# Conformer convolution weight streaming: a separate queue for the prebuilt tap matrices, a new slot plan for the pointwise weights, and matrix construction interleaved with the first FFN

A Trainium2 kernel in Tile, reviewed for correctness before it was run.

## The reference

~~~python
import math
import jax, jax.numpy as jnp
from jax import lax
import numpy as np
D_MODEL = 1024
BATCH = 1
SEQ = 512
DEPTH = 2
S5_WIDTH = D_MODEL // 2
S5_GROUP = 16
S5_GROUPS = S5_WIDTH // S5_GROUP
S5_STATE = 64
DT_MIN = 1e-3
DT_MAX = 1e-1
SB_WIDTH = D_MODEL - S5_WIDTH
SB_HEAD_DIM = 64
SB_HEADS = SB_WIDTH // SB_HEAD_DIM
SB_BLOCK = 128
EVEN_IN = S5_WIDTH + 3 * SB_WIDTH
CONV_WIDTH = D_MODEL
CONV_SIZE = 31
FFN_HIDDEN = 4 * D_MODEL
N_EVEN = (DEPTH + 1) // 2
N_ODD = DEPTH // 2
DEEPNORM_ALPHA = (2 * DEPTH) ** 0.25
DEEPNORM_BETA = (8 * DEPTH) ** -0.25
LN_EPS = 1e-5
kernel_name = "s5_stickbreak_conformer_deepnorm_hybrid"
def layer_norm(x, g, b):
    xf = x.astype(jnp.float32)
    mu = jnp.mean(xf, axis=-1, keepdims=True)
    var = jnp.mean(jnp.square(xf - mu), axis=-1, keepdims=True)
    y = (xf - mu) * lax.rsqrt(var + LN_EPS)
    return (y * g.astype(jnp.float32) + b.astype(jnp.float32)).astype(x.dtype)
def s5_mixer(u, lam_re, lam_im, log_dt, b_re, b_im, c_re, c_im, d, w_glu, b_glu):
    bsz, seq, _ = u.shape
    f32 = jnp.float32
    lam = lax.complex(jnp.minimum(lam_re.astype(f32), -1e-4), lam_im.astype(f32))
    dt = jnp.exp(log_dt.astype(f32))[:, None]
    lam_bar = jnp.exp(lam * dt)
    b_bar = ((lam_bar - 1) / lam)[..., None] * lax.complex(b_re.astype(f32), b_im.astype(f32))
    uf = u.astype(f32)
    ug = uf.reshape(bsz, seq, S5_GROUPS, S5_GROUP).astype(jnp.complex64)
    bu = jnp.einsum('blgp,gnp->blgn', ug, b_bar)
    a = jnp.broadcast_to(lam_bar, bu.shape)
    def combine(left, right):
        a_l, b_l = left
        a_r, b_r = right
        return a_r * a_l, a_r * b_l + b_r
    _, states = lax.associative_scan(combine, (a, bu), axis=1)
    c = lax.complex(c_re.astype(f32), c_im.astype(f32))
    y = jnp.real(jnp.einsum('blgn,gpn->blgp', states, c)).reshape(bsz, seq, S5_WIDTH)
    y = jax.nn.gelu(y + d.astype(f32) * uf).astype(u.dtype)
    h = y @ w_glu + b_glu
    val, gate = jnp.split(h, 2, axis=-1)
    return val * jax.nn.sigmoid(gate)
def stick_breaking_attention(q, k, v):
    bsz, seq, nh, hd = q.shape
    n_blk = seq // SB_BLOCK
    scale = hd ** -0.5
    kf = k.astype(jnp.float32)
    vf = v.astype(jnp.float32)
    key_pos = jnp.arange(seq)
    qb = q.reshape(bsz, n_blk, SB_BLOCK, nh, hd).transpose(1, 0, 2, 3, 4)
    def one_block(args):
        q_blk, blk = args
        q_pos = blk * SB_BLOCK + jnp.arange(SB_BLOCK)
        z = jnp.einsum('bqhd,bkhd->bhqk', q_blk.astype(jnp.float32), kf) * scale
        strict = key_pos[None, :] < q_pos[:, None]
        log_beta = jax.nn.log_sigmoid(z)
        log_keep = jnp.where(strict, jax.nn.log_sigmoid(-z), 0.0)
        after = lax.cumsum(log_keep, axis=3, reverse=True) - log_keep
        weights = jnp.where(strict, jnp.exp(log_beta + after), 0.0)
        return jnp.einsum('bhqk,bkhd->bqhd', weights, vf)
    out = lax.map(one_block, (qb, jnp.arange(n_blk)))
    return out.transpose(1, 0, 2, 3, 4).reshape(bsz, seq, nh * hd).astype(q.dtype)
def conformer_conv(x, w_pw1, b_pw1, w_dw, b_dw, ln_g, ln_b, w_pw2, b_pw2):
    h = x @ w_pw1 + b_pw1
    val, gate = jnp.split(h, 2, axis=-1)
    h = val * jax.nn.sigmoid(gate)
    h = lax.conv_general_dilated(
        h, w_dw[:, None, :], window_strides=(1,), padding=[(CONV_SIZE - 1, 0)],
        dimension_numbers=('NWC', 'WIO', 'NWC'), feature_group_count=CONV_WIDTH) + b_dw
    h = jax.nn.silu(layer_norm(h, ln_g, ln_b))
    return h @ w_pw2 + b_pw2
def sqrelu_mlp(x, w1, b1, w2, b2):
    return jnp.square(jax.nn.relu(x @ w1 + b1)) @ w2 + b2
def setup_inputs(seed: int = 0) -> dict:
    key = jax.random.key(seed)
    keys = jax.random.split(key, 40)
    counter = [0]
    def nk():
        k = keys[counter[0]]
        counter[0] += 1
        return k
    def nrm(shape, scale):
        return scale * jax.random.normal(nk(), shape, jnp.float32)
    D = D_MODEL
    x = nrm((BATCH, SEQ, D), 1.0)
    ln1_g = 1.0 + nrm((DEPTH, D), 0.02)
    ln1_b = nrm((DEPTH, D), 0.01)
    ln2_g = 1.0 + nrm((DEPTH, D), 0.02)
    ln2_b = nrm((DEPTH, D), 0.01)
    ffn_w1 = nrm((DEPTH, D, FFN_HIDDEN), D ** -0.5)
    ffn_b1 = nrm((DEPTH, FFN_HIDDEN), 0.01)
    ffn_w2 = nrm((DEPTH, FFN_HIDDEN, D), FFN_HIDDEN ** -0.5 * DEEPNORM_BETA)
    ffn_b2 = nrm((DEPTH, D), 0.01)
    col_scale = jnp.concatenate([jnp.ones((S5_WIDTH + 2 * SB_WIDTH,), jnp.float32),
                                 jnp.full((SB_WIDTH,), DEEPNORM_BETA, jnp.float32)])
    mix_w_in = nrm((N_EVEN, D, EVEN_IN), D ** -0.5) * col_scale
    mix_b_in = nrm((N_EVEN, EVEN_IN), 0.01)
    s5_lambda_re = -0.5 + nrm((N_EVEN, S5_GROUPS, S5_STATE), 0.01)
    s5_lambda_im = (jnp.pi * jnp.arange(S5_STATE, dtype=jnp.float32)
                    + nrm((N_EVEN, S5_GROUPS, S5_STATE), 0.01))
    s5_log_dt = jax.random.uniform(nk(), (N_EVEN, S5_GROUPS), jnp.float32,
                                   minval=math.log(DT_MIN), maxval=math.log(DT_MAX))
    s5_b_re = nrm((N_EVEN, S5_GROUPS, S5_STATE, S5_GROUP), (2 * S5_GROUP) ** -0.5)
    s5_b_im = nrm((N_EVEN, S5_GROUPS, S5_STATE, S5_GROUP), (2 * S5_GROUP) ** -0.5)
    s5_c_re = nrm((N_EVEN, S5_GROUPS, S5_GROUP, S5_STATE), (2 * S5_STATE) ** -0.5)
    s5_c_im = nrm((N_EVEN, S5_GROUPS, S5_GROUP, S5_STATE), (2 * S5_STATE) ** -0.5)
    s5_d = nrm((N_EVEN, S5_WIDTH), 1.0)
    s5_w_glu = nrm((N_EVEN, S5_WIDTH, 2 * S5_WIDTH), S5_WIDTH ** -0.5)
    s5_b_glu = nrm((N_EVEN, 2 * S5_WIDTH), 0.01)
    mix_w_out = nrm((N_EVEN, S5_WIDTH + SB_WIDTH, D), (S5_WIDTH + SB_WIDTH) ** -0.5 * DEEPNORM_BETA)
    mix_b_out = nrm((N_EVEN, D), 0.01)
    conv_w_pw1 = nrm((N_ODD, D, 2 * CONV_WIDTH), D ** -0.5)
    conv_b_pw1 = nrm((N_ODD, 2 * CONV_WIDTH), 0.01)
    conv_w_dw = nrm((N_ODD, CONV_SIZE, CONV_WIDTH), CONV_SIZE ** -0.5)
    conv_b_dw = nrm((N_ODD, CONV_WIDTH), 0.01)
    conv_ln_g = 1.0 + nrm((N_ODD, CONV_WIDTH), 0.02)
    conv_ln_b = nrm((N_ODD, CONV_WIDTH), 0.01)
    conv_w_pw2 = nrm((N_ODD, CONV_WIDTH, D), CONV_WIDTH ** -0.5 * DEEPNORM_BETA)
    conv_b_pw2 = nrm((N_ODD, D), 0.01)
    return {
        "x": x, "ln1_g": ln1_g, "ln1_b": ln1_b, "ln2_g": ln2_g, "ln2_b": ln2_b,
        "ffn_w1": ffn_w1, "ffn_b1": ffn_b1, "ffn_w2": ffn_w2, "ffn_b2": ffn_b2,
        "mix_w_in": mix_w_in, "mix_b_in": mix_b_in,
        "s5_lambda_re": s5_lambda_re, "s5_lambda_im": s5_lambda_im, "s5_log_dt": s5_log_dt,
        "s5_b_re": s5_b_re, "s5_b_im": s5_b_im, "s5_c_re": s5_c_re, "s5_c_im": s5_c_im,
        "s5_d": s5_d, "s5_w_glu": s5_w_glu, "s5_b_glu": s5_b_glu,
        "mix_w_out": mix_w_out, "mix_b_out": mix_b_out,
        "conv_w_pw1": conv_w_pw1, "conv_b_pw1": conv_b_pw1, "conv_w_dw": conv_w_dw,
        "conv_b_dw": conv_b_dw, "conv_ln_g": conv_ln_g, "conv_ln_b": conv_ln_b,
        "conv_w_pw2": conv_w_pw2, "conv_b_pw2": conv_b_pw2,
    }
def reference(x, ln1_g, ln1_b, ln2_g, ln2_b, ffn_w1, ffn_b1, ffn_w2, ffn_b2,
              mix_w_in, mix_b_in, s5_lambda_re, s5_lambda_im, s5_log_dt,
              s5_b_re, s5_b_im, s5_c_re, s5_c_im, s5_d, s5_w_glu, s5_b_glu,
              mix_w_out, mix_b_out, conv_w_pw1, conv_b_pw1, conv_w_dw, conv_b_dw,
              conv_ln_g, conv_ln_b, conv_w_pw2, conv_b_pw2):
    bsz, seq, _ = x.shape
    for layer in range(DEPTH):
        i = layer // 2
        if layer % 2 == 0:
            h = x @ mix_w_in[i] + mix_b_in[i]
            u, q, k, v = jnp.split(
                h, [S5_WIDTH, S5_WIDTH + SB_WIDTH, S5_WIDTH + 2 * SB_WIDTH], axis=-1)
            s5_out = s5_mixer(u, s5_lambda_re[i], s5_lambda_im[i], s5_log_dt[i],
                              s5_b_re[i], s5_b_im[i], s5_c_re[i], s5_c_im[i],
                              s5_d[i], s5_w_glu[i], s5_b_glu[i])
            head_shape = (bsz, seq, SB_HEADS, SB_HEAD_DIM)
            sb_out = stick_breaking_attention(q.reshape(head_shape), k.reshape(head_shape),
                                              v.reshape(head_shape))
            mix = jnp.concatenate([s5_out, sb_out], axis=-1) @ mix_w_out[i] + mix_b_out[i]
        else:
            mix = conformer_conv(x, conv_w_pw1[i], conv_b_pw1[i], conv_w_dw[i], conv_b_dw[i],
                                 conv_ln_g[i], conv_ln_b[i], conv_w_pw2[i], conv_b_pw2[i])
        x = layer_norm(DEEPNORM_ALPHA * x + mix, ln1_g[layer], ln1_b[layer])
        ffn = sqrelu_mlp(x, ffn_w1[layer], ffn_b1[layer], ffn_w2[layer], ffn_b2[layer])
        x = layer_norm(DEEPNORM_ALPHA * x + ffn, ln2_g[layer], ln2_b[layer])
    return x
_drawn_inputs = setup_inputs
def setup_inputs(seed=0):
    import zlib
    import numpy as np
    out = dict(_drawn_inputs(seed))
    spreads = {}
    factors = {'ln1_b': 3.763,
     'ln2_b': 3.84,
     'ffn_b1': 8.0,
     'ffn_b2': 6.274,
     'mix_b_in': 8.0,
     's5_lambda_re': 64.0,
     's5_lambda_im': 64.0,
     's5_log_dt': 64.0,
     's5_b_re': 64.0,
     's5_b_im': 64.0,
     's5_c_re': 64.0,
     's5_c_im': 64.0,
     's5_b_glu': 38.619,
     'mix_b_out': 7.657,
     'conv_b_pw1': 8.0,
     'conv_b_dw': 8.0,
     'conv_ln_g': 27.418,
     'conv_ln_b': 46.555,
     'conv_b_pw2': 7.878}
    for name, (base, spread) in spreads.items():
        noise = np.random.default_rng([zlib.crc32(name.encode()), seed]).standard_normal(out[name].shape)
        drawn = base * np.exp(spread * noise) if base else spread * noise
        out[name] = __import__('jax').numpy.asarray(drawn.astype(out[name].dtype))
    for name, factor in factors.items():
        out[name] = (out[name] * factor).astype(out[name].dtype)
    return out
~~~

## The kernel before

This version passed the check below.

Parts that the change does not touch are left out, as marked.

~~~python
import math
from contextlib import ExitStack
import concourse.bass as bass
import concourse.tile as tile
from concourse import mybir
from concourse.masks import make_identity
from concourse._compat import with_exitstack
F32 = mybir.dt.float32
F32R = mybir.dt.float32r
I32 = mybir.dt.int32
AF = mybir.ActivationFunctionType
ALU = mybir.AluOpType
PSUM = bass.MemoryType.PSUM
P = 128
T = 512
H = 256
D = 1024
KT = D // P
ALPHA = 4.0 ** 0.25
EPS = 1e-5
MAGIC = 12582912.0
LOG2E = 1.4426950408889634
LN2HI = 0.693359375
LN2LO = -2.12194440e-4
INV2PI = 0.15915494309189535
C1 = 6.28125
C2 = 0.0019350051879882812
C3 = 3.0199159819e-07
TWOPI = 6.2831850
GELU_C = 0.7978845608028654
GELU_A = 0.044715
CONV = 31
ON_PE = (1, 2, 3, 5, 6)
CONV_ORDER = "g0 g1 d0 g2 m1 g3 m2 g4 d4 g5 m3 g6 m5 g7 m6".split()
PE_TAPS = (10, 13)
DBUFS = 6
SHIFTS = 9
MADE_IN = ((), (0, 1), (2, 3, 4), ())
GROUP = 32
XJ = 4
LN_ON_V = "c"
FFN_BLOCKS = ((8, 8, 8, 8), (8, 8, 6, 4, 6))
LEAD = 6
AHEAD = (5, 4)
FJ = 3
BEFORE = (1, 3, 1, 2)
ATT = "sC0 sA0 sB0 sB1 wC0 wB0 sC1 wB1 vB sA1 wA0 wC1 vC wA1 vA"
MIX_BUFS = (3, 4, 1, 4, 3)
WARM = 24
QK_BUFS = (1, 1)
TABLES_FIRST = (0, 1, 2, 3)
ORDER = "q0 s0 y0 s1 y1 a0 q1 s2 y2 a1 s3 y3 q2 gelu a2 q3 glu a3".split()
class Weights:
    def __init__(self, tc, ahead):
        self.tc, self.nc, self.ahead = tc, tc.nc, ahead
        self.slots, self.units, self.raw, self.urgent, self.fence, self.hold = [], [], None, True, None, False
        self.done, self.got, self.chunk, self.ready = 0, 0, {}, {}
    def add_slots(self, pool, n):
        self.slots += [(pool, len(self.slots) + i) for i in range(n)]
    def fetch(self, i):
        key, src, nk, ncol, off, width = self.units[i]
        if key not in self.chunk:
            self.chunk[key] = self.raw.tile([P, nk, width], F32, tag="raw", name=f"raw{i}", bufs=2)
            self.nc.sync.dma_start(self.chunk[key], src)
    def prep_to(self, n):
        if self.urgent:
            with self.tc.high_priority():
                self._prep(n)
        else:
            self._prep(n)
    def _prep(self, n):
        nc = self.nc
        while self.done < min(n, len(self.units)):
            key, src, nk, ncol, off, width = self.units[self.done]
            if key[0] == "made":
                pool, s = self.slots[self.done % len(self.slots)]
                w = tuple(pool.tile([P, nk, ncol], F32R, tag=f"w{x}{s}", name=f"w{x}{self.done}", bufs=1) for x in ("hi", "lo"))
                for x, d in zip(w, src):
                    nc.gpsimd.dma_start(x.rearrange("p k n -> p (k n)")[:, : d.shape[1]], d)
                self.ready[self.done] = w
                self.done += 1
                continue
            self.fetch(self.done)
            raw = self.chunk[key][:, :, off : off + ncol]
            pool, s = self.slots[self.done % len(self.slots)]
            hi = pool.tile([P, nk, ncol], F32R, tag=f"whi{s}", name=f"whi{self.done}", bufs=1)
            lo = pool.tile([P, nk, ncol], F32R, tag=f"wlo{s}", name=f"wlo{self.done}", bufs=1)
            if key[0] == "q":
                i0 = nc.scalar.mul(hi, raw, 0.125).ins
                i1 = nc.vector.scalar_tensor_tensor(lo, raw, 0.125, hi.bitcast(F32), op0=ALU.mult, op1=ALU.subtract).ins
            else:
                i0 = nc.scalar.copy(hi, raw).ins
                i1 = nc.vector.tensor_sub(lo, raw, hi.bitcast(F32)).ins
            if self.fence:
                self.tc.add_manual_dep(i0, self.fence[0], NOSYNC, reason="behind the layer norm")
                self.tc.add_manual_dep(i1, self.fence[1], NOSYNC, reason="behind the layer norm")
            self.ready[self.done] = (hi, lo)
            self.done += 1
    def first(self):
        self._prep(1)
        self.got += 1
        return self.ready.pop(0)
    def next(self):
        self.prep_to(self.got + 1 + (0 if self.hold else self.ahead))
        r = self.ready.pop(self.got)
        self.got += 1
        return r
def units_of(name, w, k0, nk, cols, width):
    ncol = 1024 // nk
    out = []
    for c in cols:
        base = c // width * width
        src = w[k0 * P : (k0 + nk) * P, base : base + width].rearrange("(k p) n -> p k n", p=P)
        out.append(((name, k0, base), src, nk, ncol, c - base, width))
    return out
SET = {AF.Sin: "trig_and_small", AF.Exp: "natural_log_exp_and_others", AF.Ln: "natural_log_exp_and_others",
       AF.Tanh: "sigmoid_and_others", AF.Sigmoid: "sigmoid_and_others", AF.Silu: "silu_and_others",
       AF.Abs_reciprocal_sqrt: "abs_reciprocal_sqrt_and_small"}
NOSYNC = mybir.DependencyInfo(mybir.DependencyClass.NoSync, mybir.DependencyReason.DATA)
class Act:
    def __init__(self, tc):
        self.tc, self.nc, self.cur, self.load, self.run = tc, tc.nc, None, None, []
    def __call__(self, out, in_, func, **kw):
        want = SET.get(func)
        if want is None:
            return self.nc.scalar.activation(out, in_, func, **kw).ins
        if want != self.cur:
            load = self.nc.scalar.preload_act_table_set(want).ins
            for name in self.run:
                self.tc.add_manual_dep(load, name, NOSYNC, reason="table set")
            self.cur, self.load, self.run = want, load, []
        ins = self.nc.scalar.activation(out, in_, func, **kw).ins
        self.tc.add_manual_dep(ins, self.load.name, NOSYNC, reason="table set")
        self.run.append(ins.name)
@with_exitstack
def kernel_body(ctx: ExitStack, tc: tile.TileContext, a: dict, out: bass.AP):
    nc = tc.nc
    act = Act(tc)
    V, S, G, PE = nc.vector, nc.scalar, nc.gpsimd, nc.tensor
    cst = ctx.enter_context(tc.tile_pool(name="cst", bufs=1))
    pgp = ctx.enter_context(tc.tile_pool(name="pgp", bufs=1))
    def const(shape, name, dt=F32):
        return cst.tile(shape, dt, tag=name, name=name)
    def page(name, dt=F32R):
        return pgp.tile([P, T], dt, tag="pg", name=name, bufs=24)
    X = [const([P, T], f"X{j}") for j in range(KT)]
# ... lines 147 to 167 left out
    PV = const([P, nrow], "PV")
    bq8 = const([P, 4], "bq8")
    PB = const([P, 16], "PB")
    def pv(n, i):
        if n == "mix_b_in":
            return PB[:, i : i + 1]
        return PV[:, vrow[n] + i : vrow[n] + i + 1]
    def split(hi, lo, src):
        i0 = S.copy(hi, src).ins
        i1 = V.tensor_sub(lo, src, hi.bitcast(F32)).ins
        return i0.name, i1.name
    def gemm(ps, w, ksl, xs, c0, c1, start=True, stop=True):
        hi, lo = w
        n = len(xs)
        for k in range(n):
            xh, xl = xs[k]
            for i, (u, v) in enumerate(((hi, xh), (hi, xl), (lo, xh))):
                ins = PE.matmul(ps[:, c0:c1], u[:, k, ksl], v[:, c0:c1], start=start and k == 0 and i == 0,
                                stop=stop and k == n - 1 and i == 2).ins
        return ins
    wpool = ctx.enter_context(tc.tile_pool(name="mw", bufs=1))
    mix = ExitStack()
    mps = mix.enter_context(tc.tile_pool(name="mps", bufs=2, space=PSUM))
    att = mix.enter_context(tc.tile_pool(name="att", bufs=2))
    s5 = mix.enter_context(tc.tile_pool(name="s5", bufs=1))
    w_in, w_glu, w_out = a["mix_w_in"][0], a["s5_w_glu"][0], a["mix_w_out"][0]
    units = units_of("u", w_in, 0, 8, range(0, 512, 128), 128)
    for o in ORDER:
        if o[0] == "q":
            for s in range(1, 4):
                units += units_of("-qkv"[s], w_in, 0, 8, [512 * s + 128 * int(o[1])], 128)
        elif o == "glu":
            for j in range(2):
                units += units_of("glu", w_glu, 0, 4, [256 * j], 256)
                units += units_of("glu", w_glu, 0, 4, [512 + 256 * j], 256)
    units += units_of("mo", w_out, 0, 4, range(0, D, 256), 256)
    def psum(tag, name, bufs):
        return mps.tile([P, T], F32, tag=tag, name=name, bufs=bufs)
# ... lines 206 to 211 left out
    nat = s5.tile([96, P], F32, tag="nat", name="nat")
    V.memset(nat, 0.0)
    brow = s5.tile([16, P], F32, tag="brow", name="brow")
    S.dma_start(nat[0:16, :], a["s5_lambda_re"][0].rearrange("(r g) n -> r (g n)", g=2))
    S.dma_start(nat[16:32, :], a["s5_lambda_im"][0].rearrange("(r g) n -> r (g n)", g=2))
    nsm = s5.tile([96, 34], F32, tag="nsm", name="nsm")
# ... lines 218 to 222 left out
    W = Weights(tc, 2)
    W.add_slots(wpool, 3)
    W.raw, W.units = s5, units
    with tc.high_priority():
        W.fetch(0)
    xin = []
    with tc.high_priority():
        for j in range(KT):
            tag, bufs = (("spt", MIX_BUFS[3]), ("wt", MIX_BUFS[4]), ("qh", 1))[(0, 1, 0, 1, 0, 1, 0, 2)[j]]
            xt = att.tile([P, 4, P], F32, tag=tag, name=f"xin{j}", bufs=bufs)
# ... lines 233 to 235 left out
    Braw = s5.tile([P, 2, 16, 16], F32, tag="Braw", name="Braw")
    Craw = [s5.tile([P, 4, P], F32, tag="sp", name=f"Craw{i}", bufs=6) for i in range(2)]
# ... lines 238 to 243 left out
    for i in range(WARM):
        ready = PE.transpose(warm[:, :P], ident, ident).ins
    xs, w0, u0 = [], None, mm("u0")
    def u0_part(k, after):
        xh, xl = xs[k]
        for i, (u, v) in enumerate(((w0[0], xh), (w0[0], xl), (w0[1], xh))):
            ins = PE.matmul(u0, u[:, k], v, start=k == 0 and i == 0, stop=k == KT - 1 and i == 2).ins
            tc.add_manual_dep(ins, after, NOSYNC, reason="order of the first products")
            after = ins.name
        return ins
    u0_last = ready
    for j in range(KT):
        ps = (mm if j % 2 else s5ps)(f"xT{j}")
        for b in range(4):
            ins = PE.transpose(ps[:, b * P : (b + 1) * P], xin[j][:, b, :], ident).ins
            if j == 0 or j > 2:
                tc.add_manual_dep(ins, u0_last.name, NOSYNC, reason="order of the first products")
        xh, xl = page(f"x0h{j}"), page(f"x0l{j}")
        with tc.high_priority():
            W.fence = split(xh, xl, ps)
            if j == 0:
                W.fence = None
                w0 = W.first()
        S.copy(X[j], ps)
# ... lines 268 to 270 left out
        if j == 2:
            parp = zz("parp")
            ins = PE.transpose(parp[:, :96], nat, ident[:96, :96]).ins
            tc.add_manual_dep(ins, u0_last.name, NOSYNC, reason="order of the first products")
            PE.transpose(parp[:, 96:112], brow, ident[:16, :16])
            par = s5.tile([P, 96], F32, tag="par", name="par")
# ... lines 277 to 283 left out
    LR, LI, LDT, DD = par[:, 0:16], par[:, 16:32], par[:, 32:48], par[:, 64:80]
    cnt = [0]
    def small(w=16, dt=F32):
        cnt[0] += 1
        return s5.tile([P, w], dt, tag=f"sm{cnt[0]}", name=f"sm{cnt[0]}")
# ... lines 289 to 342 left out
    PW = s5.tile([P, 2, 5, 16], F32, tag="PW", name="PW")
# ... lines 344 to 347 left out
    def cmul(oR, oI, xR, xI, yR, yI, shape):
        m = [s5.tile(shape, F32, tag=f"cm{len(shape)}{i}", name="cm") for i in range(2)]
# ... lines 350 to 363 left out
    EE = s5.tile([P, 2, 4, 16], F32, tag="EE", name="EE")
# ... lines 365 to 380 left out
    cii = s5.tile([P, P], I32, tag="cii", name="cii")
    G.iota(cii, pattern=[[1, P]], base=0, channel_multiplier=0)
    cix = s5.tile([P, P], F32, tag="cix", name="cix")
# ... lines 384 to 386 left out
    def spage(name, tag="sp", bufs=6):
        return s5.tile([P, 4, P], F32, tag=tag, name=name, bufs=bufs)
# ... lines 389 to 407 left out
    Gx = s5.tile([P, 2, 4, 4, 2, 16], F32, tag="Gx", name="Gx")
    Cx = s5.tile([P, 2, 4, 5, 2, 16], F32, tag="Cx", name="Cx")
    Tx = s5.tile([P, 4, P], F32, tag="Tx", name="Tx")
    Sx = s5.tile([P, 2, 4, P], F32, tag="Sx", name="Sx")
    for t_ in (Gx, Cx, Tx, Sx):
        G.memset(t_, 0.0)
    U = s5.tile([P, 16, P], F32, tag="U", name="U")
    vv = []
    def halves(o, op, neg=False):
        def f(x, y):
            for h in range(2):
# ... lines 419 to 481 left out
    def s5_outputs(q):
        yp = s5ps(f"yp{q}")
        for r in range(4):
            o = yp[:, r * P : (r + 1) * P]
            PE.matmul(o, Tx[:, r], U[:, 4 * q + r], start=True, stop=False)
            for i in range(2):
                PE.matmul(o, Cx[:, i, r, 1:5].rearrange("p t g q -> p (t g q)"), Sx[:, i, r], start=False, stop=i == 1)
        for r in range(4):
            stt(U[:, 4 * q + r], U[:, 4 * q + r], DD[:, 4 * q + r : 4 * q + r + 1], yp[:, r * P : (r + 1) * P], ALU.mult, ALU.add)
        vv.append(U[:, 4 * q : 4 * q + 4])
    proj_last = []
    Cd = s5.tile([P, 2, 16, 16], F32, tag="Cd", name="Cd")
# ... lines 494 to 503 left out
    def in_proj(tile_i, name):
        w = W.next()
        ps = mm(name)
        proj_last[:] = [gemm(ps, w, slice(0, P), xs, 0, T)]
        return ps, pv("mix_b_in", tile_i)
    Ud = [tc.dram_tile([P, T], F32, name=f"Ud{j}") for j in range(4)]
    for j in range(4):
# ... lines 511 to 513 left out
        up = att.tile([P, T], F32, tag="wt", name=f"ue{j}", bufs=MIX_BUFS[4])
# ... lines 515 to 519 left out
    rows = s5.tile([P, 2, P], F32, tag="sp", name="rows", bufs=6)
    G.memset(rows, 0.0)
    for n in vecs:
        src = a[n].rearrange("a (r f) -> (a r) f", f=P)
        r0, m = vrow[n], a[n].shape[0] * a[n].shape[1] // P
        done = 0
        while done < m:
            half, at = divmod(r0 + done, P)
            c = min(m - done, P - at)
            nc.sync.dma_start(rows[at : at + c, half, :], src[done : done + c])
            done += c
    pvp = zz("pvp")
    for i in range(2):
        PE.transpose(pvp[:, i * P : (i + 1) * P], rows[:, i, :], ident)
    V.tensor_copy(PV, pvp[:, :nrow])
    def qkv(p):
        r = []
        for s, n in enumerate("qkv"):
            ps, b = in_proj(4 + 4 * s + p, f"{n}{p}")
            if s == 2:
                t_ = att.tile([P, T], F32, tag=n, name=f"{n}{p}")
                act(t_, ps, AF.Identity, bias=b)
            else:
                b = b if s else bq8[:, p : p + 1]
                t_ = tuple(att.tile([P, T], F32R, tag=n + x, name=f"{n}{x}{p}", bufs=QK_BUFS[s]) for x in "hl")
# ... lines 545 to 547 left out
        return r
    cat = [None] * KT
    def attention(p, q_, k_, v_):
        vps = zz(f"vt{p}")
        for b in range(4):
            PE.transpose(vps[:, b * P : (b + 1) * P], v_[:, b * P : (b + 1) * P], ident)
        vt = att.tile([P, 4, P], F32, tag="vt", name=f"vt{p}")
# ... lines 555 to 568 left out
        def scores(g):
            z = zs[g] = zz(f"z{p}{g}")
            for h, kb, o in groups[g]:
                R = slice(64 * h, 64 * h + 64)
                for i, (u, v) in enumerate(((0, 0), (0, 1), (1, 0))):
                    ins = PE.matmul(z[:, o : o + T - P * kb], k_[u][R, P * kb : P * kb + P], q_[v][R, P * kb :],
                                    start=o == 0 and i == 0, stop=i == 2, skip_group_check=True).ins
                    if o or i:
                        tc.add_manual_dep(ins, opened, NOSYNC, reason="the bank's first product")
# ... lines 578 to 580 left out
            sp = att.tile([P, T], F32, tag="spt", name=f"sp{p}{g}", bufs=MIX_BUFS[3])[:, :n]
# ... lines 582 to 586 left out
            hi = att.tile([P, n], F32R, tag=f"sh{g[0]}", name=f"sh{p}{g}", bufs=1)
            lo = att.tile([P, n], F32R, tag=f"sl{g[0]}", name=f"sl{p}{g}", bufs=1)
            split(hi, lo, sp)
            sps[g] = (hi, lo)
        def weigh(g):
            for h, kb, o in groups[g]:
                for k2 in range(3, kb - 1, -1):
                    g2, o2 = at[h, k2]
                    n = T - P * k2
                    for i in range(2):
                        PE.matmul(zs[g][:, o + P * (k2 - kb) : o + P * (k2 - kb) + n], tri if k2 == kb else negs,
                                  sps[g2][i][:, o2 : o2 + n], start=False, stop=k2 == kb and i == 1, skip_group_check=True)
            n = H if g[0] == "C" else T
            w_ = att.tile([P, T], F32, tag="wt", name=f"w{p}{g}", bufs=MIX_BUFS[4])[:, :n]
            act(w_, zs[g][:, :n], AF.Exp)
            ws_[g] = w_, mask(w_, g)
        def values(c):
            for (_, kb, o), _ in zip(groups[c + "0"], groups[c + "1"]):
                for h in range(2):
                    R = slice(64 * h, 64 * h + 64)
                    summed[h] += 1
                    ins = PE.matmul(av[R, P * kb :], vt[:, kb, R], ws_[f"{c}{h}"][0][:, o : o + T - P * kb],
                                    start=summed[h] == 1, stop=summed[h] == 4, skip_group_check=True).ins
                    tc.add_manual_dep(ins, ws_[f"{c}{1 - h}"][1], NOSYNC, reason="both heads together")
        for x in ATT.split():
            {"s": scores, "w": weigh, "v": values}[x[0]](x[1:])
        ch, cl = page(f"ch{p}"), page(f"cl{p}")
        split(ch, cl, av)
        cat[4 + p] = (ch, cl)
    ys = []
    def gelu():
        Yd = [tc.dram_tile([P, T], F32, name=f"Yd{j}") for j in range(4)]
        for q in range(4):
            g1 = spage(f"g1{q}")
            act(g1, vv[q], AF.Square)
            ts(g1, g1, GELU_A, 1.0, ALU.mult, ALU.add)
            tt(g1, g1, vv[q], ALU.mult)
            act(g1, g1, AF.Tanh, scale=GELU_C)
            stt(g1, g1, 1.0, vv[q], ALU.add, ALU.mult)
            for t in range(4):
                nc.sync.dma_start(Yd[q].rearrange("(r f) (t c) -> t f r c", r=4, t=4)[t], g1[32 * t : 32 * t + 32])
            yf = att.tile([P, T], F32, tag="wt", name=f"yf{q}", bufs=MIX_BUFS[4])
            nc.sync.dma_start(yf, Yd[q])
# ... lines 630 to 633 left out
    def glu():
        for j in range(2):
            wv, wg = W.next(), W.next()
            for i in range(2):
                m, sl = 2 * j + i, slice(i * P, (i + 1) * P)
# ... lines 639 to 646 left out
                ch, cl = page(f"gh{m}"), page(f"gl{m}")
                split(ch, cl, o)
                cat[m] = (ch, cl)
    hq = {}
# ... lines 651 to 653 left out
        elif o[0] == "a":
            attention(int(o[1]), *hq[o[1]])
        elif o[0] == "s":
            s5_states(int(o[1]))
        elif o[0] == "y":
            s5_outputs(int(o[1]))
        elif o[0] == "t":
            tables(int(o[1]))
        elif o == "gelu":
            gelu()
        else:
            glu()
    def accum(nps, xk, name, ncol, first=True, cols=((0, T),)):
        nj = ncol // P
        ws = []
        for c0, c1 in cols:
            for j in range(KT):
                if len(ws) <= j // nj:
                    ws.append(W.next())
                ps = nps(f"ac{name}{c0}{j}")
                gemm(ps, ws[j // nj], slice((j % nj) * P, (j % nj + 1) * P), xk, c0, c1)
                x = X[j][:, c0:c1]
                if first:
                    stt(x, x, ALPHA, ps[:, c0:c1], ALU.mult, ALU.add)
                else:
                    tt(x, x, ps[:, c0:c1], ALU.add)
    accum(mm, cat[0:4], "mo", 256)
    mix.close()
    wp2 = ctx.enter_context(tc.tile_pool(name="w2", bufs=1))
    hid = ctx.enter_context(tc.tile_pool(name="hid", bufs=1))
    nps_ = ctx.enter_context(tc.tile_pool(name="nps", bufs=6, space=PSUM))
    sps_ = ctx.enter_context(tc.tile_pool(name="stp", bufs=2, space=PSUM))
    HALVES = ((0, H), (H, T))
    PAD = CONV - 1
    def nps(name):
        return nps_.tile([P, T], F32, tag="n", name=name)
    def stp(name):
        return sps_.tile([P, T], F32, tag="st", name=name)
    def hpage(name, dt=F32R, w=T):
        return hid.tile([P, PAD + T + 2], dt, tag="hid", name=name, bufs=16)[:, :w]
    def tmp(name, dt=F32):
        return hid.tile([P, T], dt, tag="tmp", name=name, bufs=8)
    def new_x(name):
        return [(page(f"{name}h{j}"), page(f"{name}l{j}")) for j in range(KT)]
    made = {j: [tc.dram_tile([P, 4 * SHIFTS * P], F32, name=f"made{x}{j}") for x in "hl"] for j in ON_PE}
    units = units_of("mo", w_out, 4, 4, range(0, D, 256), 512)
    for layer in range(2):
        if layer:
            for o in CONV_ORDER:
                j = int(o[1])
                if o[0] == "g":
                    units += units_of("pw1", a["conv_w_pw1"][0], 0, 8, [P * j], 256)
                    units += units_of("pw1", a["conv_w_pw1"][0], 0, 8, [D + P * j], 256)
                elif o[0] == "m":
                    units += [(("made",), [d[:, P * n : P * min(n + 8, 36)] for d in made[j]], 8, 128, 0, 0) for n in range(0, 36, 8)]
            units += units_of("pw2", a["conv_w_pw2"][0], 0, 8, range(0, D, 128), 256)
        k0 = 0
        for nb in FFN_BLOCKS[layer]:
            units += units_of(f"f1{layer}", a["ffn_w1"][layer], 0, 8, range(k0 * P, (k0 + nb) * P, 128), 256)
            if layer == 0:
                units += units_of("f20", a["ffn_w2"][0], k0, nb, range(0, D, 1024 // nb), 256 if nb == 8 else 512)
            else:
                for c in (0, 512):
                    for k in range(k0, k0 + nb, 2):
                        units += units_of("f21", a["ffn_w2"][1], k, 2, [c], 512)
            k0 += nb
    W.add_slots(wp2, 5)
    W.raw, W.urgent, W.ahead = wp2, False, 5
    W.units += units
    class LN:
        def __init__(self, name):
# ... lines 725 to 733 left out
        def colmean(self, srcs, c0, c1, nm, other):
            last = other() if other else None
            ps = stp(f"{nm}p{self.n}{c0}")[:, c0:c1]
            with tc.issue_after(last) if last else ExitStack():
                for i, src in enumerate(srcs):
                    PE.matmul(ps, ones, src, start=i == 0, stop=i == len(srcs) - 1)
            return ps
        def norm(self, ys, c0, c1, others=(None, None)):
            mu = self.colmean([self.s[c0]], c0, c1, "m", others[0])
            sq = []
# ... lines 744 to 775 left out
    class Tail:
        def __init__(self, xk, ln, bias):
            self.xk, self.ln, self.bias, self.done = xk, ln, bias, 0
            self.ws = [W.next() for _ in range(len(xk))]
            W.fence = None
        def run(self, n):
            nj = KT // len(self.xk)
            for _ in range(n):
                h, j = divmod(self.done, KT)
                c0, c1 = HALVES[h]
                ps = nps(f"tl{self.ln.n}{c0}{j}")
                last = gemm(ps, self.ws[j // nj], slice((j % nj) * P, (j % nj + 1) * P), self.xk, c0, c1)
                x = X[j][:, c0:c1]
                if self.bias is None:
                    tt(x, ps[:, c0:c1], x, ALU.add)
                else:
                    stt(x, ps[:, c0:c1], self.bias[:, j : j + 1], x, ALU.add, ALU.add)
                self.ln.add(X[j], c0, c1)
                self.done += 1
            return last
    class Lead:
        def __init__(self, n, xs, name):
            self.n, self.xs, self.name, self.held = n, xs, name, []
        def run(self, n):
            for _ in range(n):
                W.hold = True
                self.held.append((W.next(), nps(f"{self.name}{len(self.held)}")))
                W.hold = False
                w, ps = self.held[-1]
                last = gemm(ps, w, slice(0, P), self.xs, *HALVES[0])
            return last
        def finish(self):
            self.run(self.n - len(self.held))
            for w, ps in self.held:
                gemm(ps, w, slice(0, P), self.xs, *HALVES[1])
            W.prep_to(W.got + 2)
            W.fence = None
            return [ps for _, ps in self.held]
    def tail_norm_lead(xk, name, bias, g, b, lead_n, lead_name):
        ln = LN(name)
        t = Tail(xk, ln, bias)
        t.run(KT)
        xs = new_x(f"x{name}")
        lead = Lead(lead_n, xs, lead_name)
        ln_to_x(ln, *HALVES[0], g, b, xs, [lambda n=n: t.run(n) for n in BEFORE[:2]])
        t.run(2 * KT - t.done)
        ln_to_x(ln, *HALVES[1], g, b, xs, [lambda n=n: lead.run(n) for n in BEFORE[2:]])
        return xs, lead.finish()
    def ffn1(layer, bi, k0, nb, xs, fps, first=()):
        hs = []
        for i in range(nb):
            m = k0 + i
            if i < len(first):
                ps = first[i]
            else:
                ps = fps(f"f{layer}{m}")
                gemm(ps, W.next(), slice(0, P), xs, 0, T)
            r = tmp(f"fr{layer}{m}")
            act(r, ps, AF.Relu, bias=pv("ffn_b1", 32 * layer + m))
            tt(r, r, r, ALU.mult)
            pg_ = page if (i < 4) == (bi % 2 == 0) else hpage
            hh, hl = pg_(f"hh{layer}{m}"), pg_(f"hl{layer}{m}")
            split(hh, hl, r)
            hs.append((hh, hl))
        return hs
    rb = [const([P, KT], "rb0"), res_bias("rb1", ("ln1_b", 0), ("ffn_b2", 0)), res_bias("rb2", ("ln2_b", 0), ("conv_b_pw2", 0))]
    for n in ("ln1_g", "ln2_g", "conv_ln_g"):
        c = PV[:, vrow[n] : vrow[n] + a[n].shape[0] * KT]
        ts(c, c, -0.5, None, ALU.mult, ALU.bypass)
    V.tensor_copy(rb[0], PV[:, vrow["mix_b_out"] : vrow["mix_b_out"] + KT])
    xs, first = tail_norm_lead(cat[4:8], "a", rb[0], ("ln1_g", 0), ("ln1_b", 0), LEAD, "fl0")
    wdw = hid.tile([P, KT, CONV], F32, tag="wdw", name="wdw")
    wdh = hid.tile([P, KT, CONV], F32R, tag="wdh", name="wdh")
    wdl = hid.tile([P, KT, CONV], F32, tag="wdl", name="wdl")
    mask = hid.tile([P, GROUP], F32, tag="mask", name="mask")
    NT, NU = len(ON_PE), 4 * SHIFTS
    Wd = tc.dram_tile([P, NT, CONV + 8], F32, name="Wd")
    def taps():
        for f in range(2):
# ... lines 855 to 861 left out
        V.tensor_sub(wdl, wdw, wdh.bitcast(F32))
        wp = tmp("wp")[:, : NT * (CONV + 8)].rearrange("p (t k) -> p t k", t=NT)
        V.memset(wp, 0.0)
        for i, j in enumerate(ON_PE):
# ... lines 866 to 869 left out
        tt(mask, mask, ident[:, 96:], ALU.add)
    def matrices(i):
        j = ON_PE[i]
        w = tmp(f"w4{j}")
        wr, wl = (w[:, k * 4 * NU : (k + 1) * 4 * NU] for k in range(2))
        wh = tmp(f"w4h{j}", F32R)[:, : 4 * NU]
        for p_ in range(4):
            for g in range(4):
                nc.sync.dma_start(wr[32 * p_ : 32 * p_ + 32, NU * g : NU * (g + 1)], Wd[32 * g : 32 * g + 32, i, p_ : p_ + NU])
        V.tensor_copy(wh, wr)
        V.tensor_sub(wl, wr, wh.bitcast(F32))
        for u in range(0, 4 * NU, 16):
            for x, src in enumerate((wh.bitcast(F32), wl)):
                m = tmp(f"m{j}{x}{u}", F32R)
                V.tensor_tensor(m.rearrange("p (u c) -> p u c", c=GROUP), src[:, u : u + 16].unsqueeze(2).broadcast_to([P, 16, GROUP]),
                                mask.unsqueeze(1).broadcast_to([P, 16, GROUP]), op=ALU.mult)
                nc.sync.dma_start(made[j][x][:, u * GROUP : (u + 16) * GROUP], m.bitcast(F32))
    k0 = 0
    for bi, nb in enumerate(FFN_BLOCKS[0]):
        if bi == 1:
            taps()
        hs = ffn1(0, bi, k0, nb, xs, nps, first if bi == 0 else ())
        if bi < len(FFN_BLOCKS[0]) - 1:
            accum(nps, hs, f"f0{bi}", 1024 // nb, bi == 0)
        for i in MADE_IN[bi]:
            matrices(i)
        k0 += nb
    xs, first = tail_norm_lead(hs, "b", rb[1], ("ln2_g", 0), ("ln2_b", 0), 4, "pl")
    acc, hps, czs, cps, ps, ws = ([None] * KT for _ in range(6))
    ln = LN("c")
    last = KT - 1
    def gate(j, c0=0, c1=T):
        if c0 == 0:
            if j < 2:
                ps[j] = first[2 * j : 2 * j + 2]
            else:
                ws[j], ps[j] = (W.next(), W.next()), (nps(f"pv{j}"), nps(f"pg{j}"))
            hps[j] = hpage(f"hp{j}", F32, PAD + T + 2), None, None
        vps, gps = ps[j]
        if j >= 2:
# ... lines 910 to 914 left out
        if j not in ON_PE:
# ... lines 916 to 918 left out
            if j == last:
                if c0 == 0:
                    hps[j] = hp, hpage(f"hph{j}", F32R, PAD + T), hpage(f"hpl{j}", F32R, PAD + T)
                p0 = PAD + c0 if c0 else 0
                split(*(x[:, p0 : PAD + c1] for x in hps[j][1:]), hp[:, p0 : PAD + c1])
            return
        with tc.high_priority():
            hp = hp.rearrange("c (p m) -> c p m", p=4)
            V.memset(hp[:, :, :8], 0.0)
            ph = lambda x: x.rearrange("c (n p) -> c p n", p=4)
            stt(hp[:, :, 8:], ph(vps), pv("conv_b_pw1", j), ph(sg), ALU.add, ALU.mult)
            Hd = tc.dram_tile([P, 4, P + 8], F32, name=f"Hd{j}")
# ... lines 931 to 934 left out
                nc.sync.dma_start(hr[32 * p_ : 32 * p_ + 32], hv[p_])
            hh, hl = (hpage(f"h{x}{j}", F32R, PAD + T + 2).rearrange("r (g m) -> r g m", g=4) for x in "hl")
            split(hh, hl, hr)
        hps[j] = hh, hl
    def toeplitz(j):
        hh, hl = hps[j]
        cp = nps(f"cv{j}")
        for g in range(4):
            o = cp[:, g * P : (g + 1) * P]
            for e in range(SHIFTS):
                n = SHIFTS * g + e
                if n % 8 == 0:
                    w = W.next()
                mh, ml = (x[:, n % 8] for x in w)
                for k, (u, v) in enumerate(((mh, hh), (mh, hl), (ml, hh))):
                    PE.matmul(o, u, v[:, g, e : e + P], start=e == 0 and k == 0, stop=e == SHIFTS - 1 and k == 2)
        with tc.high_priority():
            r = tmp(f"cr{j}")
            S.copy(r, cp)
            Od = tc.dram_tile([P, 4, P], F32, name=f"Od{j}")
            nc.sync.dma_start(Od, r.rearrange("r (g m) -> r g m", g=4))
            z = tmp(f"cq{j}")
            zv, ov = z.rearrange("c (q m) -> c q m", q=4), Od.rearrange("(q c) g m -> g c q m", q=4)
            for g in range(4):
                nc.sync.dma_start(zv[32 * g : 32 * g + 32], ov[g])
# ... lines 960 to 965 left out
    def taps_pe(j, c0, c1):
        _, hh, hl = hps[j]
        if c0 == 0:
            cps[j] = nps(f"cv{j}")
        n = PE_TAPS[c0 > 0]
        for t in range(n):
            dh = hid.tile([P, P], F32R, tag="dh", name=f"dh{j}{t}", bufs=DBUFS)
            dl = hid.tile([P, P], F32R, tag="dl", name=f"dl{j}{t}", bufs=DBUFS)
            act(dh, ident, AF.Copy, scale=wdh.bitcast(F32)[:, j, t : t + 1])
            act(dl, ident, AF.Copy, scale=wdl[:, j, t : t + 1])
            for i, (u, v) in enumerate(((dh, hh), (dh, hl), (dl, hh))):
                PE.matmul(cps[j][:, c0:c1], u, v[:, t + c0 : t + c1], start=t == 0 and i == 0, stop=t == n - 1 and i == 2)
    def taps_dve(j, c0=0, c1=T):
        hp = hps[j][0]
# ... lines 980 to 994 left out
        return opened
    for o in CONV_ORDER:
        j = int(o[1])
        W.ahead = AHEAD[j >= KT - 2]
# ... lines 999 to 1002 left out
        else:
            opened = taps_dve(j)
            if j == XJ:
                with tc.issue_after(opened):
                    for i in range(KT):
                        act(X[i], X[i], AF.Identity, bias=rb[2][:, i : i + 1], scale=ALPHA)
    cs_ = None
    for c0, c1 in HALVES:
        taps_pe(last, c0, c1)
# ... lines 1012 to 1016 left out
        for j in range(KT):
            y = acc[j][:, c0:c1]
            tt(y, y, r, ALU.mult)
            act(y, y, AF.Silu, bias=pv("conv_ln_b", j), scale=pv("conv_ln_g", j))
            done = split(cs_[j][0][:, c0:c1], cs_[j][1][:, c0:c1], y)
            if c0 == 0 and j == FJ:
                W.fence = done
    W.ahead = AHEAD[0]
    xs, first = tail_norm_lead(cs_, "d", None, ("ln1_g", 8), ("ln1_b", 8), LEAD, "fl1")
    XT = [None] * KT
    def residual():
# ... lines 1028 to 1030 left out
        for f in range(2):
            pss = [nps(f"xt{b}{f}") for b in range(4)]
            for b in range(4):
                for i in range(4):
                    PE.transpose(pss[b][:, i * P : (i + 1) * P], X[4 * f + i][:, b * P : (b + 1) * P], ident)
            for b in range(4):
                XT[2 * b + f] = X[4 * f + b]
                S.copy(X[4 * f + b], pss[b])
    def ffn2_tok(ps, hs, b, ws, f):
        nk = len(hs)
        for k in range(nk):
            hh, hl = (t_[:, b * P : (b + 1) * P] for t_ in hs[k])
            wh, wl = (t_[:, k % 2, :] for t_ in ws[k // 2])
            for i, (u, v) in enumerate(((hh, wh), (hl, wh), (hh, wl))):
                PE.matmul(ps, u, v, start=k == 0 and i == 0, stop=k == nk - 1 and i == 2)
    k0 = 0
    for bi, nb in enumerate(FFN_BLOCKS[1]):
        hs = ffn1(1, bi, k0, nb, xs, stp, first if bi == 0 else ())
        if bi == 0:
            residual()
        if bi < len(FFN_BLOCKS[1]) - 1:
            for f in range(2):
                pss = [nps(f"g{bi}{f}{b}") for b in range(4)]
                for k in range(0, nb, 2):
                    wh, wl = W.next()
                    for b in range(4):
                        for kk in range(2):
                            hh, hl = (t_[:, b * P : (b + 1) * P] for t_ in hs[k + kk])
                            for i, (u, v) in enumerate(((hh, wh), (hl, wh), (hh, wl))):
                                PE.matmul(pss[b], u, v[:, kk, :], start=k + kk == 0 and i == 0,
                                          stop=k + kk == nb - 1 and i == 2)
                for b in range(4):
                    tt(XT[2 * b + f], XT[2 * b + f], pss[b], ALU.add)
        k0 += nb
    gb = []
    for i, n in enumerate(("ln2_g", "ln2_b")):
# ... lines 1067 to 1070 left out
    for t_ in gb[:2]:
        act(t_, t_, AF.Copy, scale=-0.5)
    ws = [[W.next() for _ in range(nb // 2)] for _ in range(2)]
    moments = {}
    def block(b):
        st = hid.tile([P, 2, 6], F32, tag="bst", name=f"bst{b}", bufs=2)
        mv = hid.tile([P, 4], F32, tag="bmv", name=f"bmv{b}", bufs=2)
        for f in range(2):
            ps = nps(f"h{b}{f}")
            ffn2_tok(ps, hs, b, ws[f], f)
            tt(XT[2 * b + f], XT[2 * b + f], ps, ALU.add)
            V.bn_stats(st[:, f, :], XT[2 * b + f])
# ... lines 1083 to 1098 left out
_INS = ["x", "ln1_g", "ln1_b", "ln2_g", "ln2_b", "ffn_w1", "ffn_b1", "ffn_w2", "ffn_b2", "mix_w_in", "mix_b_in",
# ... lines 1100 to 1102 left out
def kernel(**inputs):
# ... lines 1104 to 1107 left out
    from concourse.bass_utils import run_bass_kernel_spmd as _run
    nc = _bacc.Bacc("TRN2", target_bir_lowering=False, num_devices=1)
    arrays, args = {}, {}
    for name in _INS:
        v = _np.ascontiguousarray(inputs[name])
        arrays[f"in_{name}_dram"] = v
        args[name] = nc.dram_tensor(f"in_{name}_dram", v.shape, _mybir.dt.from_np(v.dtype), kind="ExternalInput").ap()
    o = nc.dram_tensor("out_0_dram", (1, 512, 1024), _mybir.dt.float32, kind="ExternalOutput").ap()
# ... lines 1116 to 1120 left out
~~~

## The change

The Toeplitz tap matrices get their own `Weights` stream `M`, which cycles over the last four weight slots. The first pointwise projection then cycles over the other four, so that matrix loads and gate weights prefetch independently. Building the matrices becomes a generator that advances one step per FFN tile or accumulation, spreading the Vector work and stores through layer 0 instead of clumping it after a block. The convolution order moves `g3` ahead of `m1` to give the first matrix product more cover.

~~~diff
--- before.py
+++ after.py
@@ -30,13 +30,12 @@
 GELU_C = 0.7978845608028654
 GELU_A = 0.044715
 CONV = 31
 ON_PE = (1, 2, 3, 5, 6)
-CONV_ORDER = "g0 g1 d0 g2 m1 g3 m2 g4 d4 g5 m3 g6 m5 g7 m6".split()
+CONV_ORDER = "g0 g1 d0 g2 g3 m1 g4 m2 d4 g5 m3 g6 m5 g7 m6".split()
 PE_TAPS = (10, 13)
 DBUFS = 6
 SHIFTS = 9
-MADE_IN = ((), (0, 1), (2, 3, 4), ())
 GROUP = 32
 XJ = 4
 LN_ON_V = "c"
 FFN_BLOCKS = ((8, 8, 8, 8), (8, 8, 6, 4, 6))
@@ -53,9 +52,9 @@
 class Weights:
     def __init__(self, tc, ahead):
         self.tc, self.nc, self.ahead = tc, tc.nc, ahead
         self.slots, self.units, self.raw, self.urgent, self.fence, self.hold = [], [], None, True, None, False
-        self.done, self.got, self.chunk, self.ready = 0, 0, {}, {}
+        self.done, self.got, self.chunk, self.ready, self.few = 0, 0, {}, {}, -1
     def add_slots(self, pool, n):
         self.slots += [(pool, len(self.slots) + i) for i in range(n)]
     def fetch(self, i):
         key, src, nk, ncol, off, width = self.units[i]
@@ -71,19 +70,23 @@
     def _prep(self, n):
         nc = self.nc
         while self.done < min(n, len(self.units)):
             key, src, nk, ncol, off, width = self.units[self.done]
+            if key[0] == "pw1":
+                self.few += 1
+                pool, s = self.slots[4 + self.few if self.few < 4 else self.few % 4]
+            else:
+                self.few = -1
+                pool, s = self.slots[self.done % len(self.slots)]
             if key[0] == "made":
-                pool, s = self.slots[self.done % len(self.slots)]
                 w = tuple(pool.tile([P, nk, ncol], F32R, tag=f"w{x}{s}", name=f"w{x}{self.done}", bufs=1) for x in ("hi", "lo"))
                 for x, d in zip(w, src):
                     nc.gpsimd.dma_start(x.rearrange("p k n -> p (k n)")[:, : d.shape[1]], d)
                 self.ready[self.done] = w
                 self.done += 1
                 continue
             self.fetch(self.done)
             raw = self.chunk[key][:, :, off : off + ncol]
-            pool, s = self.slots[self.done % len(self.slots)]
             hi = pool.tile([P, nk, ncol], F32R, tag=f"whi{s}", name=f"whi{self.done}", bufs=1)
             lo = pool.tile([P, nk, ncol], F32R, tag=f"wlo{s}", name=f"wlo{self.done}", bufs=1)
             if key[0] == "q":
                 i0 = nc.scalar.mul(hi, raw, 0.125).ins
@@ -662,9 +665,9 @@
         elif o == "gelu":
             gelu()
         else:
             glu()
-    def accum(nps, xk, name, ncol, first=True, cols=((0, T),)):
+    def accum(nps, xk, name, ncol, first=True, cols=((0, T),), after=None):
         nj = ncol // P
         ws = []
         for c0, c1 in cols:
             for j in range(KT):
@@ -676,8 +679,10 @@
                 if first:
                     stt(x, x, ALPHA, ps[:, c0:c1], ALU.mult, ALU.add)
                 else:
                     tt(x, x, ps[:, c0:c1], ALU.add)
+                if after:
+                    after()
     accum(mm, cat[0:4], "mo", 256)
     mix.close()
     wp2 = ctx.enter_context(tc.tile_pool(name="w2", bufs=1))
     hid = ctx.enter_context(tc.tile_pool(name="hid", bufs=1))
@@ -695,8 +700,10 @@
         return hid.tile([P, T], dt, tag="tmp", name=name, bufs=8)
     def new_x(name):
         return [(page(f"{name}h{j}"), page(f"{name}l{j}")) for j in range(KT)]
     made = {j: [tc.dram_tile([P, 4 * SHIFTS * P], F32, name=f"made{x}{j}") for x in "hl"] for j in ON_PE}
+    M = Weights(tc, 3)
+    M.urgent = False
     units = units_of("mo", w_out, 4, 4, range(0, D, 256), 512)
     for layer in range(2):
         if layer:
             for o in CONV_ORDER:
@@ -704,9 +711,9 @@
                 if o[0] == "g":
                     units += units_of("pw1", a["conv_w_pw1"][0], 0, 8, [P * j], 256)
                     units += units_of("pw1", a["conv_w_pw1"][0], 0, 8, [D + P * j], 256)
                 elif o[0] == "m":
-                    units += [(("made",), [d[:, P * n : P * min(n + 8, 36)] for d in made[j]], 8, 128, 0, 0) for n in range(0, 36, 8)]
+                    M.units += [(("made",), [d[:, P * n : P * min(n + 8, 36)] for d in made[j]], 8, 128, 0, 0) for n in range(0, 36, 8)]
             units += units_of("pw2", a["conv_w_pw2"][0], 0, 8, range(0, D, 128), 256)
         k0 = 0
         for nb in FFN_BLOCKS[layer]:
             units += units_of(f"f1{layer}", a["ffn_w1"][layer], 0, 8, range(k0 * P, (k0 + nb) * P, 128), 256)
@@ -836,8 +843,10 @@
             pg_ = page if (i < 4) == (bi % 2 == 0) else hpage
             hh, hl = pg_(f"hh{layer}{m}"), pg_(f"hl{layer}{m}")
             split(hh, hl, r)
             hs.append((hh, hl))
+            if layer == 0 and bi:
+                next(making, None)
         return hs
     rb = [const([P, KT], "rb0"), res_bias("rb1", ("ln1_b", 0), ("ffn_b2", 0)), res_bias("rb2", ("ln2_b", 0), ("conv_b_pw2", 0))]
     for n in ("ln1_g", "ln2_g", "conv_ln_g"):
         c = PV[:, vrow[n] : vrow[n] + a[n].shape[0] * KT]
@@ -883,18 +892,21 @@
                 m = tmp(f"m{j}{x}{u}", F32R)
                 V.tensor_tensor(m.rearrange("p (u c) -> p u c", c=GROUP), src[:, u : u + 16].unsqueeze(2).broadcast_to([P, 16, GROUP]),
                                 mask.unsqueeze(1).broadcast_to([P, 16, GROUP]), op=ALU.mult)
                 nc.sync.dma_start(made[j][x][:, u * GROUP : (u + 16) * GROUP], m.bitcast(F32))
+            yield
+    making = (None for i in range(NT) for _ in matrices(i))
     k0 = 0
     for bi, nb in enumerate(FFN_BLOCKS[0]):
         if bi == 1:
             taps()
         hs = ffn1(0, bi, k0, nb, xs, nps, first if bi == 0 else ())
         if bi < len(FFN_BLOCKS[0]) - 1:
-            accum(nps, hs, f"f0{bi}", 1024 // nb, bi == 0)
-        for i in MADE_IN[bi]:
-            matrices(i)
+            accum(nps, hs, f"f0{bi}", 1024 // nb, bi == 0, after=(lambda: next(making, None)) if bi else None)
         k0 += nb
+    for _ in making:
+        pass
+    M.slots = W.slots[4:]
     xs, first = tail_norm_lead(hs, "b", rb[1], ("ln2_g", 0), ("ln2_b", 0), 4, "pl")
     acc, hps, czs, cps, ps, ws = ([None] * KT for _ in range(6))
     ln = LN("c")
     last = KT - 1
@@ -943,9 +955,9 @@
             o = cp[:, g * P : (g + 1) * P]
             for e in range(SHIFTS):
                 n = SHIFTS * g + e
                 if n % 8 == 0:
-                    w = W.next()
+                    w = M.next()
                 mh, ml = (x[:, n % 8] for x in w)
                 for k, (u, v) in enumerate(((mh, hh), (mh, hl), (ml, hh))):
                     PE.matmul(o, u, v[:, g, e : e + P], start=e == 0 and k == 0, stop=e == SHIFTS - 1 and k == 2)
         with tc.high_priority():
~~~

## The check

The check is the build for the chip, then a run in the instruction-level simulator with its race detector on. The run must end, and the outputs must be finite and agree with the reference within bounds. The ways it can end:

A. it passes
B. a data race: two accesses to the same memory (SBUF, PSUM or DRAM) that nothing orders, a PSUM bank conflict among them
C. a semaphore race: a wait that different increments can meet, or an increment or clear that is not ordered with a wait and can change what the wait sees
D. deadlock or hang: instructions wait on each other for ever, whether the build finds the cycle, the simulator stops, or the run times out
E. NaN or inf turns up in an output or on the way
F. wrong values: finite, but they differ from the reference by more than the check allows
G. a read of memory that was never written or still holds another tile's data, or an access out of bounds
H. the build refuses the kernel: no space, an operand or instruction that the hardware rules do not allow, or a check of the builder such as low-precision accumulation
I. the chip stops the program with an error

## The review, before the run

**Riskiest: slots 4 to 7, now shared by two streams.** `M.slots = W.slots[4:]` hands `M` the same pool and the same tags (`whi4`..`whi7`, `wlo4`..`wlo7`, `bufs=1`) that `W` still uses. Tiles of one tag take the slot in the order the code first writes them, and each waits for every reader of the one before. A single ring consumed in order made this safe. With two rings, the emission order has to be checked.

Unit numbers in `W`:
- The mix stage has 4 + 12 + 4 + 4 = 24 units, and the second `mo` group brings it to 28.
- Layer 0's FFN adds 4 × 16, reaching 92.
- `pw1` is therefore units 92..107 and `pw2` is 108..115. The made units no longer count in `W.done`.

Slots:
- `pw1` units 92..95 (`g0`, `g1`) get 4..7 through `4 + self.few`.
- Units 96..107 get 0..3 through `self.few % 4`.
- `pw2` returns to `self.slots[self.done % len(self.slots)]`, and 108 % 8 = 4, so units 108..111 land in slots 4..7.

When these are emitted: `next` calls `prep_to(self.got + 1 + ahead)`, with `AHEAD[0]` = 5 up to `g5`.
- After the lead, `got` is 96. `g2`, `g3` and `g4` take it to 102.
- In `g5`, the first `next` preps through 107. The second has `got` = 103 and calls `prep_to(109)`, which emits unit 108, a `pw2` weight, into slot 4.

`M` at that point has run `m1` and `m2`. Its `got` is 10 and its `done` is 13, so units 0..12 are emitted and unit 12 is the last in slot 4. During `m3`, the call with `got` = 13 emits made unit 16, also slot 4, behind `pw2` unit 108.

Made unit 16 belongs to `m5` (units 15..19). Unit 108 is released only after `Tail` "d" reads it. That tail consumes `cs_`, which follows a layer norm over all channels and so needs channel tile 5, hence `m5`, hence made unit 16. The cycle is: unit 16 waits for 108's release, 108's release waits for tail "d", tail "d" waits for `m5`, and `m5` waits for unit 16.

`g6` and `g7` repeat the pattern. With ahead 4 they emit 109 into slot 5 while made units 18..24 are still to come, and 110 and 111 into slots 6 and 7 while 23 and 24 are. Reordering other ready work does not help, because the order within a tag is fixed. No shown line holds `W` back from `pw2` until `M` is drained.

**Checked and found safe**
- Made units against `g0`/`g1`: units 92..95 are read by the lead before `M` starts, so `M` units 0..3 can follow them.
- `M` alone: ahead 3 plus the current unit fills four slots. Unit n+4 is emitted after unit n's products.
- `pw1` in slots 0..3: unit 100 waits for `g2`, 102 for `g3`, 104 for `g4`. None of them reads a made unit.
- Tail "b" holds units 84..91 in all eight slots. Units 92..96 wait for it, as before.
- The `raw` ring has two buffers. `M` never calls `fetch`, and the `pw2` chunk waits only for `pw1` conversions.
- The generator: `making` exists before the first `ffn1` call, and `taps()` runs before its first step. There are 9 yields × 5 tiles = 45 steps, of which 40 are taken in the blocks. `for _ in making` drains the rest before `M` reads.
- `tmp` has 8 buffers. `w` and `wh` hold two across yields while the `m` and `fr` tiles come and go.
- DRAM `made` tiles: writes precede reads in code and are tracked tiles, as before.
- The last made unit covers 4 of 8 columns. `toeplitz` stops at n = 35, so the unwritten half is not read.
- PSUM groups and numerics: `toeplitz` keeps its start/stop flags and its operands.

**Least trust:** slot selection for `pw2` in `_prep`, against `M.next()` in `toeplitz`. Tile's scheduler should report this at build time.

Chances: A 8%, B 1%, C 1%, D 85%, E 0.5%, F 1.5%, G 1%, H 1.5%, I 0.5%.

Forecast: D.

## The result

The version deadlocked.

~~~text
DeadlockException: Deadlock detected!
Tile dh76_7702 (needed by I-7704, InstActivation from kernel.py::129) is waiting for a slot of tag 'dh' of pool 'hid' (bufs=6); all of that tag's slots are held by dh70_7660, dh71_7667, dh72_7674, dh73_7681, dh74_7688, dh75_7695.
Tile dl76_7703 (needed by I-7705, InstActivation from kernel.py::129) is waiting for a slot of tag 'dl' of pool 'hid' (bufs=6); all of that tag's slots are held by dl70_7661, dl71_7668, dl72_7675, dl73_7682, dl74_7689, dl75_7696.
Tile raw112_8087 (needed by I-8088, InstDMACopy from kernel.py::63) is waiting for a slot of tag 'raw' of pool 'w2' (bufs=2); all of that tag's slots are held by raw108_7025, raw110_7457.
Tile whi16_7182 (needed by I-7184, InstDMACopy from kernel.py::83) is waiting for a slot of tag 'whi4' of pool 'w2' (bufs=1); all of that tag's slots are held by whi108_7027.
Tile wlo16_7183 (needed by I-7185, InstDMACopy from kernel.py::83) is waiting for a slot of tag 'wlo4' of pool 'w2' (bufs=1); all of that tag's slots are held by wlo108_7028.
Tile whi109_7242 (needed by I-7244, InstTensorCopy from kernel.py::95) is waiting for a slot of tag 'whi5' of pool 'w2' (bufs=1); all of that tag's slots are held by whi17_7210.
Tile whi22_7425 (needed by I-7427, InstDMACopy from kernel.py::83) is waiting for a slot of tag 'whi6' of pool 'w2' (bufs=1); all of that tag's slots are held by whi18_7313.
Tile wlo22_7426 (needed by I-7428, InstDMACopy from kernel.py::83) is waiting for a slot of tag 'wlo6' of pool 'w2' (bufs=1); all of that tag's slots are held by wlo18_7314.
Tile whi111_7463 (needed by I-7465, InstTensorCopy from kernel.py::95) is waiting for a slot of tag 'whi7' of pool 'w2' (bufs=1); all of that tag's slots are held by whi19_7341.
If the tiles on a line above must be live at the same time, raise bufs= for their tag or give some of them another tag.
  line 1128, in kernel: with _tile.TileContext(nc) as tc:
~~~

## The repair

A later version passed the same check. Against the failing version:

~~~diff
--- before.py
+++ after.py
@@ -65,21 +65,21 @@
         if self.urgent:
             with self.tc.high_priority():
                 self._prep(n)
         else:
             self._prep(n)
     def _prep(self, n):
         nc = self.nc
         while self.done < min(n, len(self.units)):
             key, src, nk, ncol, off, width = self.units[self.done]
-            if key[0] == "pw1":
+            if key[0] in ("pw1", "pw2"):
                 self.few += 1
-                pool, s = self.slots[4 + self.few if self.few < 4 else self.few % 4]
+                pool, s = self.slots[4 + self.few if self.few < 4 else self.few % (4 if self.few < 20 else 8)]
             else:
                 self.few = -1
                 pool, s = self.slots[self.done % len(self.slots)]
             if key[0] == "made":
                 w = tuple(pool.tile([P, nk, ncol], F32R, tag=f"w{x}{s}", name=f"w{x}{self.done}", bufs=1) for x in ("hi", "lo"))
                 for x, d in zip(w, src):
                     nc.gpsimd.dma_start(x.rearrange("p k n -> p (k n)")[:, : d.shape[1]], d)
                 self.ready[self.done] = w
                 self.done += 1
~~~

## Why

**Fault.** The change splits one ordered stream into two that share tags. `M.slots = W.slots[4:]` gives `M` the tags `whi4`..`whi7` and `wlo4`..`wlo7`, each with `bufs=1`. In `_prep` only `pw1`, after its first four units, is steered away from them. `pw2` still takes `pool, s = self.slots[self.done % len(self.slots)]`.

**Numbers in W.** The mix stage has 24 units, the second `mo` group 4, and layer 0's FFN 64. So `pw1` is 92..107 and `pw2` is 108..115. Since 108 % 8 = 4, units 108..111 go to slots 4..7.

**Emission order.**
- The lead leaves `got` at 96, and `g2`, `g3`, `g4` take it to 102.
- The second `next` of `g5` calls `prep_to(109)` and writes unit 108 into slot 4.
- `m1` and `m2` have by then taken `M.got` to 10 and `M.done` to 13. In `m3`, the call with `got` = 13 writes made unit 16, and 16 % 4 = 0 is `W.slots[4]`, the same slot.

Unit 108 therefore stands first in code order and made unit 16 second. The message agrees: `whi16_7182` waits for tag `whi4`, held by `whi108_7027`, and the `wlo4` line is the same.

**Cycle.**
- Unit 108 is read only by `Tail` "d". Every product there contracts over all eight tiles of `cs_`, channel tile 5 included.
- Tile 5 comes from `toeplitz(5)`, which reads made units 15..19.
- Unit 16 cannot be loaded until 108 is released, so neither ends.

**Other lines of the message.** Units 17, 18 and 19 hold slots 5, 6 and 7, because `toeplitz(5)` is stuck before them. Behind them wait `whi109`, made unit 22 and `whi111`. `raw112` waits because conversions out of `raw108` and `raw110` are stuck too. These follow from the first knot.

Units 109 and 111 would also block later made units: 21 follows 109 in slot 5, and 23 follows 111 in slot 7. No made unit follows 110 in slot 6. The `dh` and `dl` lines concern `taps_pe`, which stands after the stalled matrix products in code. The message does not show what exactly holds its matmuls.

**Before.** Made units sat in `W` in consumption order, and every `pw2` unit came after the last of them. No `pw2` tile could stand ahead of a made tile in a tag.

**Repair.** Both changed lines are needed, by reading; neither was run alone.
- `if key[0] in ("pw1", "pw2"):` lets the counter `few` run on, so 108..115 have `few` 16..23.
- `self.few % (4 if self.few < 20 else 8)` puts 108..111 in slots 0..3, behind units 104..107. Those are read by `g6` and `g7`, which read no made unit.
- Units 112..115 go to slots 4..7. They are first written in `Tail` "d", after every `M.next()` in code order, so no made unit stands behind them.

This cures the cycle; it does not hide it. The new `CONV_ORDER`, the generator `making` and the `after` argument stay as they were, and the repaired version passed.

**Margin.** The lookahead leaves no slack, while any bound from 16 to 20 gives the same slots. The last `next` of `g7` calls `prep_to(112)`, which ends at unit 111. With `AHEAD[1]` = 5 it would write unit 112 into slot 4 ahead of made unit 24, and the arithmetic gives a cycle again (not run).

## On a chip

The build raises `DeadlockException` when the `TileContext` closes, so no program reaches a chip. The waits form a real cycle in the code. If such a program were issued, it would hang on unsatisfiable dependencies, a cause the Trainium skill names in "Debugging Trainium Hangs"; this was not run.

## The review in hindsight

The review chose the right letter and named the cycle the message reports. The step that decided it was counting both streams to the same slot: `prep_to(109)` in `g5` writes unit 108, and the call with `got` = 13 in `m3` writes made unit 16 behind it. It then followed unit 108's reader through `cs_` back to `m5`.

Two details are loose.
- "`g6` and `g7` repeat the pattern" does not hold for unit 110. Made unit 22 is written before it, and no made unit follows in slot 6, so it closes no cycle. Counting `M.next` through `m5` and `m6` shows this.
- "the `pw2` chunk waits only for `pw1` conversions" does not cover the chunk of unit 112. It waits for `raw108` or `raw110` to be released, as the `raw112` line shows. That is a consequence of the cycle and does not affect the forecast.

## What to carry to other kernels

When one prefetch stream is split in two, list for every shared tag the tiles of both streams in the order the code first writes them. Then ask of each early tile whether its last reader depends on a tile that stands behind it in that tag. Include the units that lookahead brings in from the next stage: here the last `pw1` calls pulled in `pw2` weights. If a slot plan depends on how far the lookahead reaches, recount it whenever the lookahead changes.
